# A change to a kernel

A Trainium2 kernel in Tile. Each change is traced through the code before it is run; then its result is given, and at the end why.

## The inputs

From the reference program:

~~~python
D_MODEL = 1024
BATCH = 1
SEQ = 256
DEPTH = 1
D_A = D_MODEL
CONV_A = 31
D_B = D_MODEL
CONV_B = 3
SPLITS = (D_A, 2 * D_A, 2 * D_A + D_B, 2 * D_A + 2 * D_B, 2 * D_A + 3 * D_B,
          2 * D_A + 3 * D_B + D_MODEL)
N_IN = 2 * D_A + 3 * D_B + 2 * D_MODEL
N_EXPERTS = 32
TOP_K = 4
D_FF = D_MODEL
SWIGLU_LIMIT = 7.0
SWIGLU_ALPHA = 1.702
EXPERT_BLOCK = 256
DEEPNORM_ALPHA = (2.0 * DEPTH) ** 0.25
DEEPNORM_BETA = (8.0 * DEPTH) ** -0.25
LN_EPS = 1e-5
kernel_name = "hybrid_conformer_shortconv_moe_deepnorm_adaln"
_first_inputs = setup_inputs
_narrow_inputs = setup_inputs
~~~

The reference program's inputs, by name, type and shape:

~~~text
x: float32 [1, 256, 1024]
c: float32 [1, 1024]
ada_w: float32 [1, 1024, 6144]
ada_b: float32 [1, 6144]
w_in: float32 [1, 1024, 7168]
b_in: float32 [1, 7168]
conv_a_w: float32 [1, 31, 1024]
conv_a_b: float32 [1, 1024]
ln_a_g: float32 [1, 1024]
ln_a_b: float32 [1, 1024]
conv_b_w: float32 [1, 3, 1024]
w_pa: float32 [1, 1024, 1024]
b_pa: float32 [1, 1024]
w_pb: float32 [1, 1024, 1024]
w_o: float32 [1, 1024, 1024]
ln1_g: float32 [1, 1024]
ln1_b: float32 [1, 1024]
router_w: float32 [1, 1024, 32]
router_b: float32 [1, 32]
w1: float32 [1, 32, 1024, 2048]
b1: float32 [1, 32, 2048]
w2: float32 [1, 32, 1024, 1024]
b2: float32 [1, 32, 1024]
ln2_g: float32 [1, 1024]
ln2_b: float32 [1, 1024]
~~~

## The kernel

This version passes the check below. Parts that the changes do not touch are left out, as marked.

~~~python
import numpy as np
from contextlib import ExitStack
import concourse.bass as bass
import concourse.tile as tile
from concourse import mybir
from concourse.masks import make_identity
from concourse._compat import with_exitstack
F32 = mybir.dt.float32
F32R = mybir.dt.float32r
BF16 = mybir.dt.bfloat16
I32 = mybir.dt.int32
AF = mybir.ActivationFunctionType
ALU = mybir.AluOpType
AX = mybir.AxisListType
PSUM = bass.MemoryType.PSUM
ENG = mybir.EngineType
D = 1024
SEQ = 256
KT = D // 128
NT = SEQ // 128
NE = 32
# ... lines 22 to 24 left out
SLOT = 32
NUNIT = SEQ // SLOT
KSTEP = 4
MAIN = 5
ALPHA = 2.0 ** 0.25
EPS = 1e-5
LIMIT = 7.0
SW_ALPHA = 1.702
BIG = 3.0e38
WBUFS = 12
XBUFS = 5
_PK = [("b_in", 56), ("conv_a_w", 8 * CONV_A), ("conv_a_b", 8), ("ln_a_g", 8),
       ("ln_a_b", 8), ("conv_b_w", 8 * CONV_B), ("b_pa", 8), ("router_w", 8 * NE)]
OFF = {}
_o = 0
for _n, _w in _PK:
# ... lines 41 to 46 stand in the diff
    n = int(np.prod(shape))
    a = tile_[:, off:off + (n // 2 if dtype == BF16 else n)]
    if dtype != F32:
        a = a.bitcast(dtype)
    if len(shape) == 1:
        return a
    return a.rearrange("p (a b) -> p a b", a=shape[0])
class Banks:
    def __init__(self, banks):
        self.banks, self.n = banks, 0
    def tile(self, shape, dtype, name=None, tag=None):
        self.n += 1
        a = self.banks[self.n % len(self.banks)][0:shape[0], 0:int(np.prod(shape[1:]))]
        if len(shape) == 2:
            return a
        names = "abc"[:len(shape) - 1]
# ... lines 63 to 69 stand in the diff
    keep = ctx.enter_context(tc.tile_pool(name="keep", bufs=1))
    state = {"pools": [wpool] * WBUFS, "n": 0}
    def wtile():
        pool = state["pools"][state["n"] % len(state["pools"])]
        state["n"] += 1
        return pool.tile([128, 2048], F32, name="wchunk")
    def wload(src):
        w = wtile()
        if len(src.shape) == 3:
            nc.sync.dma_start(w.rearrange("p (k f) -> p k f", k=src.shape[1]), src)
        else:
            nc.sync.dma_start(w, src)
        return w
    pc_ = keep.tile([128, 56], F32, name="pc_")
    nc.sync.dma_start(pc_, cond)
    c_in, ada_b = pc_[:, 0:8], pc_[:, 8:56]
    b1c = keep.tile([128, NE * 16], F32, name="b1c")
    identf = keep.tile([128, 128], F32, name="identf")
    make_identity(nc, identf)
    identb = keep.tile([128, 128], BF16, name="identb")
    nc.vector.tensor_copy(identb, identf)
    slot_id = keep.tile([128, 2, 4, SLOT], F32, name="slot_id")
    nc.gpsimd.iota(slot_id, pattern=[[SLOT, 2], [0, 4], [1, SLOT]], base=1, channel_multiplier=0,
                   allow_small_or_imprecise_dtypes=True)
    tri = keep.tile([128, 128], BF16, name="tri")
    onesb = keep.tile([128, 128], BF16, name="onesb")
    nc.vector.memset(onesb, 1.0)
    epsc = keep.tile([128, 1], F32, name="epsc")
    nc.vector.memset(epsc, EPS)
    modT = keep.tile([128, 48], F32, name="modT")
    rb = keep.tile([128, NE], F32, name="rb")
    csr = keep.tile([128, KT, 32], F32, name="csr")
    posm = keep.tile([128, NT, NE], F32, name="posm")
    gates = keep.tile([128, NT, NE], F32, name="gates")
    gpart = keep.tile([128, NT, NE, 3], BF16, name="gpart")
# ... lines 105 to 110 stand in the diff
            enumerate((KT * SEQ, KT * (PADA + SEQ), KT * SEQ, 1024))]
    nx = _view(slot[0], (NT, D))
    cv = _view(slot[0], (KT, SEQ))
    ya = _view(slot[1], (KT, PADA + SEQ))
    u32 = _view(slot[2], (KT, SEQ))
    yb = _view(slot[2], (KT, SEQ))
    mT = _view(slot[2], (KT, SEQ))
    X = _view(slot[1], (NT, D))
    n1 = _view(slot[0], (NT, D))
    acc = _view(slot[0], (NT, D))
    g2b, ln2g, ln2b = _view(slot[2], (D,)), _view(slot[2], (D,), D), _view(slot[3], (D,))
    npart = [_view(slot[2], (NT, D), 0, BF16), _view(slot[2], (NT, D), 1024, BF16), _view(slot[3], (NT, D), 0, BF16)]
    for t in range(NT):
        nc.sync.dma_start(nx[:, t, :], x[t * 128:(t + 1) * 128, :])
    def ln_stats(pool, pieces, tag):
        st = pool.tile([128, len(pieces), 6], F32, name=f"st{tag}")
        for i, p in enumerate(pieces):
# ... lines 128 to 138 left out
    def split(hi, lo, src, eng):
        nc.scalar.copy(hi, src)
        eng.tensor_tensor(lo, src, hi.bitcast(F32), op=ALU.subtract)
    def ada_mm(pp, v, ch):
        pm = pp.tile([128, 128], F32, name="pm", tag="c")
        for kh in range(2):
            w = wload(ada_w[4 * v + 2 * ch + kh])
# ... lines 146 to 151 left out
    def ada_out(pp, sm, v, ch, pm, bias=0.0):
        ms = sm.tile([128, 2, 128], F32, name="ms", tag="sg")
        nc.scalar.copy(ms[:, 0, :], pm)
# ... lines 155 to 157 left out
        nc.vector.scalar_tensor_tensor(modT[:, i:i + 4], pt[:, :, 0], bias, ada_b[:, i:i + 4], op0=ALU.add, op1=ALU.add)
    def ada2_mm(pp, v):
        pm = pp.tile([128, 2, 128], F32, name="pm2", tag="c")
        for q in range(4):
            w = wload(ada_w[4 * v + q])
# ... lines 163 to 168 left out
    def ada2_out(pp, sm, v, pm, bias=0.0):
        ms = sm.tile([128, 2, 128], F32, name="ms", tag="sg")
        nc.scalar.copy(ms, pm)
# ... lines 172 to 175 left out
        nc.vector.scalar_tensor_tensor(modT[:, i:i + 8].rearrange("p (g c) -> p c g", c=2), pt[:, :, :, 0], bias,
                                       ada_b[:, i:i + 8].rearrange("p (g c) -> p c g", c=2), op0=ALU.add, op1=ALU.add)
    def bcast_vec(pp, v, dst):
        for h in range(2):
            pb = pp.tile([128, 4, 128], F32, name="pb", tag="c")
            for k in range(4):
                c = 8 * v + 4 * h + k
                nc.tensor.matmul(pb[:, k, :], modT[:, c:c + 1].to_broadcast([128, 128]), identf, start=True, stop=True)
            nc.scalar.copy(dst[:, h * 512:(h + 1) * 512], pb.rearrange("p k c -> p (k c)"))
    xstack = ctx.enter_context(ExitStack())
    with ExitStack() as p1:
        sm = p1.enter_context(tc.tile_pool(name="sm", bufs=2))
# ... lines 188 to 196 left out
        psm = p1.enter_context(tc.tile_pool(name="psm", bufs=4, space=PSUM))
# ... lines 198 to 200 left out
        nc.vector.tensor_copy(csr, cs[:, :, None].to_broadcast([128, KT, 32]))
# ... lines 202 to 214 left out
        uh = fr.tile([128, KT, SEQ], F32R, name="uh")
        ul = fr.tile([128, KT, SEQ], F32R, name="ul")
        yh = fry.tile([128, KT, SEQ], F32R, name="yh")
        yl = fry.tile([128, KT, SEQ], F32R, name="yl")
        for h in range(2):
            pm0, pm1 = ada_mm(psm, 0, h), ada_mm(psm, 1, h)
            ada_out(psm, sm, 0, h, pm0)
            ada_out(psm, sm, 1, h, pm1, 1.0)
            if h == 1:
                nc.sync.dma_start(pk, packed)
            for kt in range(4 * h, 4 * h + 4):
                nc.scalar.activation(u32[:, kt, 0:128], tps[0, h][:, kt % 4, :], AF.Identity,
                                     bias=modT[:, kt:kt + 1], scale=modT[:, 8 + kt:9 + kt])
                nc.vector.tensor_scalar(u32[:, kt, 128:256], tps[1, h][:, kt % 4, :], modT[:, 8 + kt:9 + kt],
                                        modT[:, kt:kt + 1], op0=ALU.mult, op1=ALU.add)
# ... lines 230 to 233 left out
        def conv_taps(b):
            def first(b):
                nc.vector.tensor_scalar(cv[:, b, :], ya[:, b, 0:SEQ], par("conv_a_w", b * CONV_A),
                                        par("conv_a_b", b), op0=ALU.mult, op1=ALU.add)
            def tap(b, k):
                nc.vector.scalar_tensor_tensor(cv[:, b, :], ya[:, b, k:k + SEQ], par("conv_a_w", b * CONV_A + k),
                                               cv[:, b, :], op0=ALU.mult, op1=ALU.add)
            for bb in (b - 1, b):
                conv.append(lambda bb=bb: first(bb))
            for k in range(1, CONV_A):
                for bb in (b - 1, b):
                    conv.append(lambda bb=bb, k=k: tap(bb, k))
# ... lines 246 to 248 left out
        def ev_gate(dst):
            def f(b, ps, bias):
                nc.scalar.activation(dst[:, b % 2, :], ps, AF.Sigmoid, bias=bias)
            return f
        def ev_copy(dst):
            def f(b, ps, bias):
                nc.scalar.activation(dst[:, b % 2, :], ps, AF.Identity, bias=bias)
            return f
        def ev_aval(gate):
            def f(b, ps, bias):
                nc.vector.scalar_tensor_tensor(ya[:, b, PADA:], ps, bias, gate[:, b % 2, :], op0=ALU.add, op1=ALU.mult)
# ... lines 260 to 297 left out
        def section_y(src, c, ev):
            for j in range(2):
                items.append(("blk", src[c], j, 2 * c + j, (yh, yl), ev, None))
        def hook(f):
            items.append(("hook", f))
        def aux():
            return sm.tile([128, 2, SEQ], F32, name="aux")
# ... lines 305 to 317 left out
        hook(lambda: cell.__setitem__("pm2", ada2_mm(psm, 2)))
        for c in range(4):
            hook(lambda c=c: cell.__setitem__(("b", c), aux()))
            section(Z_GB, c, lazy(ev_gate, ("b", c)))
            if c == 0:
                hook(lambda: ada2_out(psm, sm, 2, cell["pm2"]))
            section_y(w_pb, c, lazy(ev_pb, ("b", c)))
        def ln_mean():
            drain(10000)
            onesd = sm.tile([128, 128], F32, name="onesd", bufs=1)
            nc.gpsimd.memset(onesd, 1.0 / D)
            pmu = psm.tile([128, SEQ], F32, name="pmu", tag="c")
# ... lines 330 to 332 left out
        def ln_center(b0, b1):
            for b in range(b0, b1):
                nc.vector.tensor_tensor(cv[:, b, :], cv[:, b, :], cell["pmu"], op=ALU.subtract)
                sq = sm.tile([128, SEQ], F32, name="sq", tag="t1", bufs=4)
                nc.scalar.activation(sq, cv[:, b, :], AF.Square)
                cell["sq", b] = sq
        def ln_var(b0, b1):
            if b0 == 0:
                cell["pvar"] = psm.tile([128, SEQ], F32, name="pvar", tag="c")
            for b in range(b0, b1):
                nc.tensor.matmul(cell["pvar"], cell["onesd"], cell["sq", b], start=(b == 0), stop=(b == KT - 1))
        def ln_rstd():
            rs = sm.tile([128, SEQ], F32, name="rs", tag="rr", bufs=3)
            v = sm.tile([128, SEQ], F32, name="rv", tag="rr", bufs=3)
            t_ = sm.tile([128, SEQ], F32, name="rt", tag="rr", bufs=3)
            nc.vector.tensor_scalar(v, cell["pvar"], EPS, None, op0=ALU.add)
            nc.vector.tensor_scalar(rs.bitcast(I32), v.bitcast(I32), 1, None, op0=ALU.logical_shift_right)
            nc.vector.tensor_scalar(rs.bitcast(I32), rs.bitcast(I32), -1, 0x5f3759df, op0=ALU.mult, op1=ALU.add)
            for _ in range(3):
                nc.vector.tensor_tensor(t_, rs, rs, op=ALU.mult)
                nc.vector.scalar_tensor_tensor(t_, t_, -0.5, v, op0=ALU.mult, op1=ALU.mult)
                nc.vector.scalar_tensor_tensor(rs, t_, 1.5, rs, op0=ALU.add, op1=ALU.mult)
            cell["rs"] = rs
        def ln_norm(b0, b1):
            for b in range(b0, b1):
                nc.vector.tensor_tensor(cv[:, b, :], cv[:, b, :], cell["rs"], op=ALU.mult)
            for b in range(b0, b1):
                nc.vector.tensor_scalar(cv[:, b, :], cv[:, b, :], par("ln_a_g", b), par("ln_a_b", b),
                                        op0=ALU.mult, op1=ALU.add)
        def ln_silu(b0, b1):
            for b in range(b0, b1):
                sg = sm.tile([128, SEQ], F32, name="sgm", tag="t1", bufs=4)
                nc.scalar.activation(sg, cv[:, b, :], AF.Sigmoid)
                nc.vector.tensor_tensor(cv[:, b, :], cv[:, b, :], sg, op=ALU.mult)
                cell["sg", b] = sg
        def ln_split(b0, b1):
            for b in range(b0, b1):
# ... lines 370 to 379 left out
        hook(lambda: cell.__setitem__("pm3", ada2_mm(psm, 3)))
        section(Z_GA, 2, ev_zga)
        hook(lambda: ada2_out(psm, sm, 3, cell["pm3"]))
# ... lines 383 to 387 left out
        hook(lambda: cell.__setitem__("pm4", ada2_mm(psm, 4)))
        hook(lambda: ln_silu(4, 8))
        hook(lambda: ln_split(4, 8))
        hook(lambda: ada2_out(psm, sm, 4, cell["pm4"], 1.0))
        for c in range(4):
            section_y(w_pa, c, ev_pa)
        blks = [it for it in items if it[0] == "blk"]
# ... lines 395 to 397 left out
        def prepare(n):
            if n >= len(blks):
                return
            _, src, j, b, ops, ev, sec = blks[n]
            if j == 0:
                loaded["w"] = wload(src)
# ... lines 404 to 407 left out
        for it in items:
            if it[0] == "hook":
                it[1]()
                continue
            _, src, j, b, (rh, rl), ev, sec = it
            hi, lo = ready.pop(n)
            ps = psz.tile([128, SEQ], F32, name="zps", tag="z")
# ... lines 415 to 420 left out
            ev(b, ps, par("b_in", sec * 8 + b) if sec is not None else None)
# ... lines 422 to 425 left out
        g1b = _view(slot[3], (D,))
        lnw = _view(slot[2], (2, D))
# ... lines 428 to 431 left out
        def prep_wo(n):
# ... lines 433 to 435 left out
            if kh == 0:
                wo["w"] = wload(w_o[c])
            pool = pcs if n % 4 < 2 else wop
            hi = pool.tile([128, 4, 256], F32R, name="whi")
            lo = pool.tile([128, 4, 256], F32R, name="wlo")
            split(hi, lo, wo["w"].rearrange("p (k c) -> p k c", k=KT)[:, 4 * kh:4 * kh + 4, :],
                  nc.vector if n < 2 or n % 4 == 3 else nc.gpsimd)
            wo[n] = hi, lo
        for n in range(3):
            prep_wo(n)
        bcast_vec(psm, 2, g1b)
        nc.gpsimd.dma_start(X, x.rearrange("(t p) d -> p t d", p=128))
# ... lines 448 to 453 stand in the diff
            for kh in range(2):
                hi, lo = wo.pop(2 * c + kh)
                for t in range(NT):
                    ts_ = slice(t * 128, (t + 1) * 128)
                    for k in range(4):
                        kt = 4 * kh + k
                        nc.tensor.matmul(ps[t], uh[:, kt, ts_], hi[:, k, :], start=(kt == 0), stop=False)
                        nc.tensor.matmul(ps[t], ul[:, kt, ts_], hi[:, k, :], start=False, stop=False)
                        nc.tensor.matmul(ps[t], uh[:, kt, ts_], lo[:, k, :], start=False, stop=(kt == KT - 1))
                prep_wo(2 * c + kh + 3)
            cs_ = slice(c * 256, (c + 1) * 256)
            gy = [sm.tile([128, 256], F32, name="gy", tag="t1", bufs=4) for t in range(NT)]
            steps = [lambda t: nc.vector.tensor_tensor(gy[t], ps[t], g1b[:, cs_], op=ALU.mult),
                     lambda t: nc.vector.scalar_tensor_tensor(X[:, t, cs_], X[:, t, cs_], ALPHA, gy[t],
                                                              op0=ALU.mult, op1=ALU.add),
                     lambda t: nc.vector.bn_stats(stats[t][:, c, :], X[:, t, cs_])]
# ... lines 470 to 479 left out
        pm5 = ada2_mm(psm, 5)
        wstack.close()
        xpool = xstack.enter_context(tc.tile_pool(name="xpool", bufs=XBUFS, side="right", reuse_waits="tile"))
        late = p1.enter_context(tc.tile_pool(name="late", bufs=1, reuse_waits="tile"))
        u2T = late.tile([128, KT, SEQ], F32, name="u2T")
# ... lines 485 to 490 left out
        HS = [slice(0, 512), slice(512, 1024)]
        def stats_u(t):
            for h in range(2):
                nc.vector.bn_stats(st2[t][:, h, :], X[:, t, HS[h]])
# ... lines 495 to 498 left out
        def u2_a(t):
            for h in range(2):
                if t == 0:
                    nc.scalar.activation(n1[:, t, HS[h]], X[:, t, HS[h]], AF.Identity, bias=nb2[t], scale=rs2[t])
                else:
                    nc.vector.tensor_scalar(n1[:, t, HS[h]], X[:, t, HS[h]], rs2[t], nb2[t], op0=ALU.mult, op1=ALU.add)
# ... lines 505 to 508 left out
        def u2_b(t, h, eng):
            for k in range(4):
                kt = 4 * h + k
                dst = u2T[:, kt, t * 128:(t + 1) * 128]
                if eng is nc.scalar:
                    nc.scalar.activation(dst, tpn[t, h][:, k, :], AF.Identity, bias=modT[:, 24 + kt:25 + kt],
                                         scale=modT[:, 32 + kt:33 + kt])
                else:
                    nc.vector.tensor_scalar(dst, tpn[t, h][:, k, :], modT[:, 32 + kt:33 + kt],
                                            modT[:, 24 + kt:25 + kt], op0=ALU.mult, op1=ALU.add)
        def x1_a(h):
            nc.vector.scalar_tensor_tensor(X[:, 0, HS[h]], X[:, 0, HS[h]], mvr[0][:, 0:1], lnw[:, 0, HS[h]],
# ... lines 521 to 526 left out
        for h in range(2):
            nc.scalar.activation(X[:, 1, HS[h]], X[:, 1, HS[h]], AF.Identity, bias=nbr, scale=rsr[1])
            nc.gpsimd.tensor_tensor(X[:, 1, HS[h]], X[:, 1, HS[h]], lnw[:, 0, HS[h]], op=ALU.mult)
        for h in range(2):
            nc.vector.scalar_tensor_tensor(X[:, 0, HS[h]], X[:, 0, HS[h]], rsr[0], lnw[:, 1, HS[h]],
                                           op0=ALU.mult, op1=ALU.add)
        stats_u(0)
        nc.scalar.activation(rs2[0], mv2[0][:, 1:2], AF.Sqrt, bias=epsc)
        nc.vector.tensor_tensor(X[:, 1, HS[0]], X[:, 1, HS[0]], lnw[:, 1, HS[0]], op=ALU.add)
        scale_u(0)
        u2_a(0)
        nc.vector.tensor_tensor(X[:, 1, HS[1]], X[:, 1, HS[1]], lnw[:, 1, HS[1]], op=ALU.add)
# ... lines 539 to 544 left out
        nc.scalar.copy(npart[0][:, 0, :], n1[:, 0, :])
        u2_b(1, 0, nc.vector)
        u2_b(1, 1, nc.scalar)
        pl = psm.tile([128, SEQ], F32, name="pl", tag="c")
        for kt in range(KT):
            g = kt % 4
            nc.tensor.matmul(pl[32 * g:32 * g + 32, :], par("router_w", kt * NE, NE), u2T[:, kt, :],
# ... lines 552 to 556 left out
        ls = sm.tile([128, SEQ], F32, name="ls", bufs=1)
        nc.scalar.copy(ls, pl)
        sub(nc.vector, n1[:, 1, :], n1[:, 1, :], npart[0][:, 1, :])
        nc.scalar.copy(npart[1][:, 0, :], n1[:, 0, :])
        nc.scalar.copy(npart[1][:, 1, :], n1[:, 1, :])
        sub(nc.gpsimd, npart[2][:, 0, :], n1[:, 0, :], npart[1][:, 0, :])
        ada2_out(psm, sm, 5, pm5)
        NP = NE + 4
        for t in range(NT):
            plt = psm.tile([128, 4, NE], F32, name="plt", tag="c")
            nc.tensor.transpose(plt.rearrange("p g e -> p (g e)"), ls[:, t * 128:(t + 1) * 128], identf)
            l4 = sm.tile([128, NE], F32, name="l4")
            nc.vector.tensor_reduce(l4, plt.rearrange("p g e -> p e g"), axis=AX.X, op=ALU.add)
            nc.vector.tensor_tensor(lg[:, t, 0:NE], l4, rb, op=ALU.add)
# ... lines 571 to 573 left out
        for t in range(NT):
            rp = sm.tile([128, NP], F32, name="rp")
            nc.vector.match_replace(rp, m8s[t], lg[:, t, :], -BIG)
            rps.append(rp)
        for t in range(NT):
            nc.vector.tensor_tensor(sel[:, t, :], rps[t][:, 0:NE], lg[:, t, 0:NE], op=ALU.not_equal)
        pc = psm.tile([128, NT + 1, NE], F32, name="pc", tag="c")
        nc.tensor.matmul(pc[:, 0, :], tri, sel[:, 0, :], start=True, stop=True)
        nc.tensor.matmul(pc[:, 1, :], onesb, sel[:, 0, :], start=True, stop=False)
        nc.tensor.matmul(pc[:, 1, :], tri, sel[:, 1, :], start=False, stop=True)
        nc.tensor.matmul(pc[:, 2, :], onesb, sel[:, 0, :], start=True, stop=False)
        nc.tensor.matmul(pc[:, 2, :], onesb, sel[:, 1, :], start=False, stop=True)
# ... lines 586 to 591 stand in the diff
            nc.vector.tensor_scalar(dl, lg[:, t, 0:NE], m8s[t][:, 4:5], 0.0, op0=ALU.subtract, op1=ALU.min)
            sg = sm.tile([128, NE], F32, name="esg")
            nc.scalar.activation(sg, dl, AF.Sigmoid)
            om = sm.tile([128, NE], F32, name="eom")
            nc.vector.tensor_scalar(om, sg, -1.0, 1.0, op0=ALU.mult, op1=ALU.add)
            nc.vector.reciprocal(om, om)
            nc.vector.tensor_tensor(sg, sg, om, op=ALU.mult)
            ssum = sm.tile([128, 1], F32, name="ssum")
            nc.vector.scalar_tensor_tensor(sg, sg, 1.0, sel[:, t, :], op0=ALU.mult, op1=ALU.mult, accum_out=ssum)
            nc.vector.reciprocal(ssum, ssum)
            nc.vector.tensor_scalar(gates[:, t, :], sg, ssum, None, op0=ALU.mult)
        gr = sm.tile([128, NT, NE], F32, name="gr", bufs=1)
        nc.scalar.copy(gpart[:, :, :, 0], gates)
        nc.vector.tensor_tensor(gr, gates, gpart[:, :, :, 0], op=ALU.subtract)
        nc.scalar.copy(gpart[:, :, :, 1], gr)
        nc.vector.tensor_tensor(gpart[:, :, :, 2], gr, gpart[:, :, :, 1], op=ALU.subtract)
    with ExitStack() as p2:
        one = p2.enter_context(tc.tile_pool(name="one", bufs=1, reuse_waits="tile"))
        sm = p2.enter_context(tc.tile_pool(name="sm2", bufs=1, reuse_waits="tile"))
        psb = p2.enter_context(tc.tile_pool(name="psb", bufs=1, space=PSUM))
        state["pools"] = [wpool] * WBUFS + [xpool] * XBUFS
        state["n"] = 0
        ph = [psb.tile([128, 512], F32, name=f"ph{i}") for i in range(4)]
        py = [psb.tile([128, 512], F32, name=f"py{i}") for i in range(2)]
        px = psb.tile([128, 512], F32, name="px")
        pcm = psb.tile([128, 512], F32, name="pcm")
        ph.append(pcm)
        pcb = [py[0], py[1], px, pcm]
        spare = Banks([px, pcm])
        wide = (2, 2, 2, 2, 1, 1)
        dds = [one.tile([128, NT, n, 4 * SLOT], BF16, name=f"dd{i}") for i, n in enumerate(wide)]
        xts = [one.tile([128, KT, n, SLOT], F32, name=f"xt{i}") for i, n in enumerate((2, 2, 2, 1))]
        acts = [one.tile([128, 4, 2, SLOT], F32, name=f"act{i}") for i in range(MAIN)]
        ys = [one.tile([128, D], F32, name=f"ys{i}") for i in range(2)]
        cms = [one.tile([128, NT * 128], F32, name=f"cm{i}") for i in range(2)]
        nc.gpsimd.memset(ys[1], 0.0)
        yt = [one.tile([128, 256], F32, name=f"yt{i}") for i in range(2)]
        cm_extra = acts[2].rearrange("p a b c -> p (a b c)")
        g2g = one.tile([128, 256], F32, name="g2g")
        def place(e, u):
            i, at = (e % 2, e % 2) if u < 2 else (u // 2 * 2 + e % 2, 1 + u // 2)
            return dds[i][:, :, u % 2], xts[at][:, :, u % 2]
        def gather(e, i, at, u, n):
# ... lines 635 to 643 stand in the diff
            for kt in range(KT):
                for t in range(NT):
                    for c in range(3):
                        nc.tensor.matmul(pv[:, kt], npart[c][:, t, kt * 128:(kt + 1) * 128],
                                         dds[i][:, t, 0:n, 0:SLOT], start=(t == 0 and c == 0), stop=(t == 1 and c == 2))
            for op, v in ((ALU.mult, modT[:, 32:40]), (ALU.add, modT[:, 24:32])):
                xt = xts[at][:, :, 0:n]
                nc.vector.tensor_tensor(xt, pv if op is ALU.mult else xt,
                                        v[:, :, None, None].to_broadcast([128, KT, n, SLOT]), op=op)
            yield
        def up(e, u, w, kt, i, xt=None):
            if xt is None:
                xt = place(e, u)[1]
            for g in range(4):
                nc.tensor.matmul(ph[i][32 * g:32 * g + 32, :], xt[:, kt], w[kt][:, g * 512:(g + 1) * 512],
                                 start=(kt == 0), stop=(kt == KT - 1), skip_group_check=True)
        def turn(i, at):
            hs = xts[at].rearrange("p k u s -> p (k u s)")
            nc.scalar.copy(hs, ph[i])
# ... lines 663 to 681 stand in the diff
                m, r = 32, slice(32 * block, 32 * block + 32)
# ... lines 683 to 689 stand in the diff
            nc.scalar.copy(cm[r, :], pcm[r, 0:NT * 128])
            for kt in range(KT):
                for g in range(4):
                    o = (kt % 2) * 1024 + g * 256
# ... lines 694 to 699 stand in the diff
                nc.vector.scalar_tensor_tensor(out_, y[:, 0:256], gs, gain, op0=ALU.mult, op1=ALU.mult)
# ... lines 701 to 710 stand in the diff
                    nc.tensor.matmul(pcb[2 * t + h], cms[i][:, t * 128:(t + 1) * 128], ys[i][:, h * 512:h * 512 + 512],
                                     start=True, stop=True)
                    if dst is not None:
                        a = dst[:, t, h * 512:h * 512 + 512]
                        nc.vector.tensor_tensor(a, a, pcb[2 * t + h], op=ALU.add)
        def extra(e, w, n, u=MAIN):
            if u == NUNIT:
                return
            with tc.If(n > u * SLOT):
                i = 3 - e % 2
# ... lines 721 to 729 stand in the diff
                        r = slice(32 * g, 32 * g + 32)
                        nc.tensor.matmul(pcb[g][:, 0:256], cm_extra[r, t * 128:(t + 1) * 128], yt[0][r, :],
                                         start=True, stop=True)
                    for g in range(4):
                        a = acc[:, t, g * 256:(g + 1) * 256]
                        nc.vector.tensor_tensor(a, a, pcb[g][:, 0:256], op=ALU.add)
                extra(e, w, n, u + 1)
                if u == MAIN:
                    for _ in gather(e, 2 + e % 2, 2, 2, 2):
                        pass
        def nested(n, f, u=1):
            if u < MAIN:
                with tc.If(n > u * SLOT):
                    f(u)
                    nested(n, f, u + 1)
        def bias_term(b2c):
            gatesT = sm.tile([NE, NT, 128], F32, name="gatesT", tag="sg")
            for t in range(NT):
                pg = spare.tile([NE, 128], F32)
                nc.tensor.transpose(pg, gates[:, t, :], identf)
                nc.vector.tensor_copy(gatesT[:, t, :], pg)
            for half in range(2):
                hs_ = slice(half * 512, half * 512 + 512)
                for t in range(NT):
# ... lines 754 to 764 stand in the diff
                    pass
# ... lines 766 to 792 stand in the diff
                    if e % 4 == 0:
                        combine(0, acc)
                    with tc.If(ns[e - 1][0] > SLOT):
                        combine(1, acc)
                if kt % KSTEP == KSTEP - 1:
                    def more(u):
# ... lines 799 to 806 stand in the diff
                swiglu(e, 4)
            swiglu(e, 0)
            if not last:
                next(following)
                with tc.If(n > SLOT):
                    swiglu(e, 1)
                unit_down(e, 0, w)
                more_places(e + 1)
                def unit(u):
                    if u + 1 < 4:
                        with tc.If(n > (u + 1) * SLOT):
# ... lines 818 to 844 stand in the diff
        mo = [one.tile([128, 2], F32, name=f"mo{t}") for t in range(NT)]
        ro = [one.tile([128, 1], F32, name=f"ro{t}") for t in range(NT)]
        nbo = one.tile([128, 1], F32, name="nbo")
        HS = [slice(0, 512), slice(512, 1024)]
        combine(0, None)
        for t in range(NT):
            for h in range(2):
                a = X[:, t, HS[h]]
                nc.vector.tensor_tensor(a, a, pcb[2 * t + h], op=ALU.add)
# ... lines 854 to 859 left out
        for h in range(2):
            a = X[:, 0, HS[h]]
            nc.scalar.activation(a, a, AF.Identity, bias=nbo, scale=ro[0])
            nc.gpsimd.tensor_tensor(a, a, ln2g[:, HS[h]], op=ALU.mult)
        for h in range(2):
            a = X[:, 1, HS[h]]
            nc.vector.scalar_tensor_tensor(a, a, mo[1][:, 0:1], ln2g[:, HS[h]], op0=ALU.subtract, op1=ALU.mult)
            if h == 0:
                nc.vector.reciprocal(ro[1], ro[1])
        for h in range(2):
            for t in range(NT):
                a = X[:, t, HS[h]]
                if t:
                    nc.vector.scalar_tensor_tensor(a, a, ro[1], ln2b[:, HS[h]], op0=ALU.mult, op1=ALU.add)
                else:
                    nc.vector.tensor_tensor(a, a, ln2b[:, HS[h]], op=ALU.add)
                (nc.scalar if t else nc.sync).dma_start(out[t * 128:(t + 1) * 128, HS[h]], a)
def _chunks(w, cols):
    n = w.shape[1] // cols
    return np.ascontiguousarray(w.reshape(KT, 128, n, cols).transpose(2, 1, 0, 3)).reshape(n, 128, KT * cols)
def _cols(v):
    return v.reshape(-1, 128).T
def kernel(**inputs):
    import concourse.bacc as bacc
    from concourse.bass_utils import run_bass_kernel_spmd
    a = {k: np.asarray(v) for k, v in inputs.items()}
    pieces = {
# ... lines 887 to 893 left out
        "router_w": a["router_w"][0].reshape(KT, 128, NE).transpose(1, 0, 2).reshape(128, -1),
    }
    b1 = a["b1"][0].reshape(NE, 4, 4, 128).transpose(3, 0, 2, 1).reshape(128, -1)
    aw = a["ada_w"][0]
    ada = np.concatenate([
        _chunks(aw[:, :2 * D], 512).reshape(4, 128, 2, 2048).transpose(0, 2, 1, 3).reshape(8, 128, 2048),
        aw[:, 2 * D:].reshape(4, 2, 128, 4, D).transpose(3, 0, 2, 1, 4).reshape(16, 128, 2048)])
    arrays = {
        "x": a["x"][0],
        "cond": np.concatenate([_cols(a["c"][0]), _cols(a["ada_b"][0])], axis=1),
        "packed": np.concatenate([pieces[n] for n, _ in _PK], axis=1),
        "ada_w": ada,
        "w_in": _chunks(a["w_in"][0], 256),
        "w_pa": _chunks(a["w_pa"][0], 256),
        "w_pb": _chunks(a["w_pb"][0], 256),
        "w_o": _chunks(a["w_o"][0], 256),
        "ln1": np.concatenate([a["ln1_g"], a["ln1_b"]]),
        "ln2": np.concatenate([a["ln2_g"], a["ln2_b"]]),
        "router_b": a["router_b"],
        "w1": a["w1"][0],
# ... lines 914 to 919 stand in the diff
    for name, v in arrays.items():
        v = np.ascontiguousarray(v)
        feed[f"in_{name}_dram"] = v
        args.append(nc.dram_tensor(f"in_{name}_dram", v.shape, mybir.dt.from_np(v.dtype), kind="ExternalInput").ap())
    o = nc.dram_tensor("out_0_dram", (1, SEQ, D), F32, kind="ExternalOutput").ap()
    with tile.TileContext(nc) as tc:
        mixer_moe_kernel(tc, *args, o[0])
    r = run_bass_kernel_spmd(nc, [feed], core_ids=[0])
    return r.results[0]["out_0_dram"]
~~~

## The check

Each version is built for the chip and then run in the instruction-level simulator with its race detector on. The run must end, and the outputs must be finite and agree with the reference within bounds. A version can fail by a data race, a semaphore race, a deadlock, NaN or inf, wrong values, a read of memory that it has not written, or a refusal by the build. The simulator fills memory that was never written with NaN and refuses most reads of bytes that still belong to an earlier tile. Tile gives a tile its slot at its first write; tiles of one tag take their slots in the order in which the code first writes them, while other ready work may be reordered; a deadlock over slots is found when the kernel is built.

## Change 1, to the kernel above

~~~diff
--- before.py
+++ after.py
@@ -41,6 +41,18 @@
     OFF[_n] = _o
     _o += _w
 NPK = _o
+FIXED = 2
+_RANKS = [NE - FIXED - 1, NE - FIXED - 2]
+for _i in range((NE - FIXED - 2) // 2):
+    _RANKS += [_i, NE - FIXED - 3 - _i]
+def _plan():
+    e = np.arange(NE, dtype=np.float32)
+    free = e >= FIXED
+    mul, add = np.where(free, NE, 0), np.where(free, NE - 1 - e, -1)
+    rank_at = np.concatenate([np.full(FIXED, -1), _RANKS])
+    fixed = np.diag(np.where(free, 0, 1))
+    rows = [np.broadcast_to(v, (NE, NE)) for v in (mul, add, rank_at)] + [fixed]
+    return np.concatenate(rows + [v[:, None] for v in (mul, add, e)], axis=1).astype(np.float32)
 A_VAL, A_GATE, GB, GC, HB, Z_GA, Z_GB = range(7)
 CONV_STEP = {A_VAL: 5, A_GATE: 5, GC: 4, HB: 2, GB: 5, Z_GB: 6, None: 6, Z_GA: 6}
 def _view(tile_, shape, off=0, dtype=F32):
@@ -63,7 +75,7 @@
         return a.rearrange(f"p ({' '.join(names)}) -> p {' '.join(names)}",
                            **{c: shape[k + 1] for k, c in enumerate(names)})
 @with_exitstack
-def mixer_moe_kernel(ctx, tc, x, cond, packed, ada_w, w_in, w_pa, w_pb, w_o, ln1, ln2, router_b, w1, b1, w2, b2, out):
+def mixer_moe_kernel(ctx, tc, x, cond, packed, ada_w, w_in, w_pa, w_pb, w_o, ln1, ln2, router_b, w1, b1, w2, b2, plan, out):
     nc = tc.nc
     ctx.enter_context(tc.manual_schedule())
     wpool = ctx.enter_context(tc.tile_pool(name="wpool", bufs=WBUFS))
@@ -105,6 +117,13 @@
     counts = keep.tile([128, NE], I32, name="counts")
     lg = keep.tile([128, NT, NE + 4], F32, name="lg")
     nc.gpsimd.memset(lg, BIG)
+    plan_ = keep.tile([NE, 4 * NE + 3], F32, name="plan_")
+    cf = keep.tile([NE, NE], F32, name="cf")
+    cc = keep.tile([NE, 1], F32, name="cc")
+    oc = keep.tile([128, 2, NE], I32, name="oc")
+    pos_c = [keep.tile([128, NT], F32, name=f"pos{i}") for i in range(2)]
+    gate_c = [keep.tile([128, NT, 3], BF16, name=f"gate{i}") for i in range(2)]
+    b1_c = [keep.tile([128, 16], F32, name=f"b1_{i}") for i in range(2)]
     m8s = [keep.tile([128, 8], F32, name=f"m8_{t}") for t in range(NT)]
     sel = keep.tile([128, NT, NE], BF16, name="sel")
     slot = [keep.tile([128, n], F32, name=f"slot{i}") for i, n in
@@ -448,6 +467,7 @@
         for i in range(2):
             nc.gpsimd.dma_start(lnw[:, i, :], ln1[i:i + 1, :].to_broadcast([128, D]))
         nc.gpsimd.dma_start(b1c, b1)
+        nc.gpsimd.dma_start(plan_, plan)
         nc.gpsimd.dma_start(rb, router_b.to_broadcast([128, NE]))
         for c in range(4):
             ps = [psz.tile([128, SEQ], F32, name=f"yps{t}", tag="z") for t in range(NT)]
@@ -586,6 +606,11 @@
         sub(nc.vector, npart[2][:, 1, 0:512], n1[:, 1, 0:512], npart[1][:, 1, 0:512])
         nc.vector.tensor_tensor(posm, pc[:, 0:NT, :], sel, op=ALU.mult)
         nc.vector.tensor_copy(counts, pc[:, NT, :])
+        nc.scalar.copy(cf, pc[0:NE, NT, :])
+        pcc = psm.tile([NE, 1], F32, name="pcc", tag="c")
+        for t in range(NT):
+            nc.tensor.matmul(pcc, sel[:, t, :], onesb[:, 0:1], start=(t == 0), stop=(t == NT - 1))
+        nc.scalar.copy(cc, pcc)
     def softmax(sm):
         for t in range(NT):
             dl = sm.tile([128, NE], F32, name="dl")
@@ -635,9 +660,9 @@
             for t in range(NT):
                 dst = dds[i][:, t, 0:n].rearrange("p u (g s) -> p u g s", g=4)
                 if u == 0:
-                    nc.vector.tensor_scalar(dst, slot_id[:, 0:n], posm[:, t, e:e + 1], None, op0=ALU.is_equal)
+                    nc.vector.tensor_scalar(dst, slot_id[:, 0:n], pos_c[e % 2][:, t:t + 1], None, op0=ALU.is_equal)
                 else:
-                    nc.vector.tensor_scalar(dst, slot_id[:, 0:n], float(u * SLOT), posm[:, t, e:e + 1],
+                    nc.vector.tensor_scalar(dst, slot_id[:, 0:n], float(u * SLOT), pos_c[e % 2][:, t:t + 1],
                                             op0=ALU.add, op1=ALU.is_equal)
             yield
             pv = px[:, 0:KT * n * SLOT].rearrange("p (k u s) -> p k u s", k=KT, u=n)
@@ -663,19 +688,19 @@
             pt = ph[i].rearrange("p (f g s) -> p f g s", f=4, g=4)
             for f in range(4):
                 nc.tensor.transpose(pt[:, f].rearrange("p g s -> p (g s)"), hs[:, f * 128:(f + 1) * 128], identf)
-        def swiglu(e, i):
+        def swiglu(e, i, to=None):
             pt = ph[i].rearrange("p (f g s) -> p f g s", f=4, g=4)
             hb = sm.tile([128, 4, 4, SLOT], F32, name="hb")
             glu, lin = hb[:, :, 0:2, :], hb[:, :, 2:4, :]
-            b1v = b1c[:, e * 16:e * 16 + 16].rearrange("p (f g) -> p f g", f=4)[:, :, :, None].to_broadcast([128, 4, 4, SLOT])
+            b1v = b1_c[e % 2].rearrange("p (f g) -> p f g", f=4)[:, :, :, None].to_broadcast([128, 4, 4, SLOT])
             nc.vector.tensor_tensor(hb, pt, b1v, op=ALU.add)
             nc.vector.tensor_scalar(glu, glu, LIMIT, None, op0=ALU.min)
             sg = sm.tile([128, 4, 2, SLOT], F32, name="sg")
             nc.scalar.activation(sg, glu, AF.Sigmoid, scale=SW_ALPHA)
             nc.vector.tensor_scalar(lin, lin, LIMIT, -LIMIT, op0=ALU.min, op1=ALU.max)
             nc.vector.scalar_tensor_tensor(lin, lin, 1.0, glu, op0=ALU.add, op1=ALU.mult)
-            nc.vector.tensor_tensor(acts[i], lin, sg, op=ALU.mult)
-        def down(e, dd, w, i, to, cm, block=None, gain=None):
+            nc.vector.tensor_tensor(acts[i if to is None else to], lin, sg, op=ALU.mult)
+        def down(e, dd, w, i, to, cm, block=None, gain=None, then=None):
             act, y, out_, m = acts[i], py[i % 2], yt[i % 2], 128
             r = slice(0, 128)
             if block is not None:
@@ -683,7 +708,7 @@
             for t in range(NT):
                 nc.tensor.matmul(pcm[r, t * 128:(t + 1) * 128], dd[:, t, 0:m], identb, start=True, stop=True)
             for t in range(NT):
-                nc.tensor.matmul(pcm[:, NT * 128:NT * 128 + 3], dd[:, t], gpart[:, t, e, :],
+                nc.tensor.matmul(pcm[:, NT * 128:NT * 128 + 3], dd[:, t], gate_c[e % 2][:, t, :],
                                  start=(t == 0), stop=(t == NT - 1))
             gs = sm.tile([128, 1], F32, name="gs")
             nc.vector.tensor_reduce(gs, pcm[:, NT * 128:NT * 128 + 3], axis=AX.X, op=ALU.add)
@@ -694,6 +719,8 @@
                     nc.tensor.matmul(y[32 * g:32 * g + 32, 0:256], act[:, kt % 4, kt // 4, :],
                                      w[8 + kt // 2][:, o:o + 256], start=(kt == 0), stop=(kt == KT - 1),
                                      skip_group_check=True)
+            if then:
+                then()
             if gain is None:
                 nc.scalar.activation(out_, y[:, 0:256], AF.Copy, scale=gs)
             else:
@@ -701,10 +728,10 @@
             if block is not None:
                 for g in range(4):
                     nc.vector.tensor_copy(to[r, g * 256:(g + 1) * 256], out_[32 * g:32 * g + 32, :])
-        def unit_down(e, u, w, gain=None):
+        def unit_down(e, u, w, gain=None, then=None):
             if u == 1:
                 nc.vector.memset(cms[1], 0.0)
-            down(e, place(e, u)[0], w, u, ys[u > 0], cms[u > 0], (u - 1) if u else e % 4, gain)
+            down(e, place(e, u)[0], w, u, ys[u > 0], cms[u > 0], (u - 1) if u else e % 4, gain, then)
         def combine(i, dst):
             for t in range(NT):
                 for h in range(2):
@@ -721,9 +748,9 @@
                 for _ in gather(e, i, 2, u, 1):
                     pass
                 for kt in range(KT):
-                    up(e, u, w, kt, 0, xts[2][:, :, 0])
-                turn(0, 2)
-                swiglu(e, 0)
+                    up(e, u, w, kt, 3, xts[2][:, :, 0])
+                turn(3, 2)
+                swiglu(e, 3, 0)
                 down(e, dds[i][:, :, 0], w, 0, None, cm_extra)
                 for t in range(NT):
                     for g in range(4):
@@ -754,11 +781,53 @@
                     pa = spare.tile([128, 512], F32)
                     nc.tensor.matmul(pa, gatesT[:, t, :], b2c[:, hs_], start=True, stop=True)
                     nc.vector.tensor_tensor(acc[:, t, hs_], acc[:, t, hs_], pa, op=ALU.add)
-        def count(e, engines):
-            return nc.values_load(counts[0:1, e:e + 1], engines=engines, min_val=0, max_val=SEQ,
-                                  skip_runtime_bounds_check_because="an expert has at most all tokens")
+        def value(a, top, engines):
+            return nc.values_load(a, engines=engines, min_val=0, max_val=top,
+                                  skip_runtime_bounds_check_because="an expert, or how many tokens it has")
         def counts_of(e):
-            return count(e, (ENG.PE, ENG.Activation, ENG.DVE)), count(e, (ENG.PE,))
+            a = counts[0:1, e:e + 1] if e < FIXED else oc[0:1, 1, e:e + 1]
+            if e >= FIXED:
+                which[e] = value(oc[0:1, 0, e:e + 1], NE - 1, (ENG.DVE,))
+            return value(a, SEQ, (ENG.PE, ENG.Activation, ENG.DVE)), value(a, SEQ, (ENG.PE,))
+        def fetch_positions(e):
+            i = e if e < FIXED else which[e]
+            nc.vector.tensor_copy(pos_c[e % 2], posm[:, :, bass.ds(i, 1)].rearrange("p t a -> p (t a)"))
+        def fetch(e):
+            i = e if e < FIXED else which[e]
+            nc.vector.tensor_copy(gate_c[e % 2], gpart[:, :, bass.ds(i, 1), :].rearrange("p t a c -> p (t a) c"))
+            nc.vector.tensor_copy(b1_c[e % 2], b1c[:, bass.ds(i * 16, 16)])
+        def weights(e):
+            if e < FIXED:
+                i, n = e, value(counts[0:1, e:e + 1], SEQ, (ENG.SP,)) if e else None
+            else:
+                i, n = (value(oc[0:1, v, e:e + 1], (NE - 1, SEQ)[v], (ENG.SP,)) for v in range(2))
+            w = []
+            for k in range(12):
+                if k < KT:
+                    src = w1[bass.ds(i, 1), k * 128:(k + 1) * 128, :].rearrange("a p f -> p a f")
+                else:
+                    src = w2[bass.ds(i, 1), (k - KT) * 256:(k - KT + 1) * 256, :].rearrange("a (k p) f -> p (a k) f", p=128)
+                t = wtile()
+                always = e == 0 or e == 1 and k < WBUFS + XBUFS - 12
+                nc.sync.dma_start(t.rearrange("p (k f) -> p k f", k=src.shape[1]), src, cond=None if always else n > 0)
+                w.append(t)
+            return w
+        def rank():
+            mul, add, at, fixed = (plan_[:, i * NE:(i + 1) * NE] for i in range(4))
+            kr = sm.tile([NE, NE], F32, name="kr")
+            kc = sm.tile([NE, 1], F32, name="kc")
+            rk = sm.tile([NE, 1], F32, name="rk")
+            nc.vector.tensor_tensor(kr, cf, mul, op=ALU.mult)
+            nc.vector.tensor_scalar(kc, cc, plan_[:, 4 * NE:4 * NE + 1], plan_[:, 4 * NE + 1:4 * NE + 2],
+                                    op0=ALU.mult, op1=ALU.add)
+            nc.vector.tensor_tensor(kr, kr, add, op=ALU.add)
+            nc.vector.tensor_scalar(kr, kr, kc, None, op0=ALU.is_gt)
+            nc.vector.tensor_reduce(rk, kr, axis=AX.X, op=ALU.add)
+            nc.vector.scalar_tensor_tensor(kr, at, rk, fixed, op0=ALU.is_equal, op1=ALU.add)
+            po = spare.tile([128, 2, NE], F32)
+            for i, v in enumerate((plan_[:, 4 * NE + 2:4 * NE + 3], cc)):
+                nc.tensor.matmul(po[:, i, :], v.to_broadcast([NE, 128]), kr, start=True, stop=True)
+            nc.vector.tensor_copy(oc, po)
         def more_places(e):
             with tc.If(ns[e][0] > 2 * SLOT):
                 for _ in gather(e, 2 + e % 2, 2, 2, 2):
@@ -766,27 +835,40 @@
                 with tc.If(ns[e][0] > 4 * SLOT):
                     for _ in gather(e, 4 + e % 2, 3, 4, 1):
                         pass
+        which = {}
+        fetch_positions(0)
         start = gather(0, 0, 0, 0, 2)
         next(start)
         nc.vector.tensor_tensor(npart[2][:, 1, 512:], n1[:, 1, 512:], npart[1][:, 1, 512:], op=ALU.subtract)
         next(start)
         nc.gpsimd.memset(acc, 0.0)
         ns = {0: counts_of(0)}
+        rank()
         more_places(0)
+        ns[1] = counts_of(1)
         for e in range(NE):
             last = e == NE - 1
             n, npe = ns[e]
-            w = [wload(w1[e, k * 128:(k + 1) * 128, :]) for k in range(KT)]
-            w += [wload(w2[e, c * 256:(c + 1) * 256, :].rearrange("(k p) f -> p k f", p=128)) for c in range(4)]
+            w = weights(e)
             if e == 2:
                 b2w = wtile()
                 nc.sync.dma_start(b2w[0:NE, 0:D], b2)
             if not last:
+                fetch_positions(e + 1)
                 following = gather(e + 1, (e + 1) % 2, (e + 1) % 2, 0, 2)
                 next(following)
             if e == 0:
                 softmax(sm)
+                fetch(0)
             extra(e, w, n)
+            if last:
+                bcast_vec(spare, 5, g2b)
+                for g in range(4):
+                    r = slice(32 * g, 32 * g + 32)
+                    nc.vector.tensor_copy(g2g[r, :], g2b[r, g * 256:(g + 1) * 256])
+                nc.vector.tensor_tensor(ys[0][0:96, :], ys[0][0:96, :], g2b[0:96, :], op=ALU.mult)
+                for i, dst in enumerate((ln2g, ln2b)):
+                    nc.sync.dma_start(dst, ln2[i:i + 1, :].to_broadcast([128, D]))
             for kt in range(KT):
                 up(e, 0, w, kt, 0)
                 if e and kt == 1:
@@ -799,8 +881,8 @@
                         for k in range(kt - KSTEP + 1, kt + 1):
                             up(e, u, w, k, u)
                     nested(npe, more)
-                if kt == 5 and not last:
-                    ns[e + 1] = counts_of(e + 1)
+                if kt == 5 and e + 2 < NE:
+                    ns[e + 2] = counts_of(e + 2)
             turn(0, e % 2)
             nested(n, lambda u: turn(u, 2 if u % 2 else e % 2))
             with tc.If(n > 4 * SLOT):
@@ -818,27 +900,22 @@
                             swiglu(e, u + 1)
                     unit_down(e, u, w)
                 nested(n, unit)
+                fetch(e + 1)
             else:
-                bcast_vec(spare, 5, g2b)
-                for g in range(4):
-                    r = slice(32 * g, 32 * g + 32)
-                    nc.vector.tensor_copy(g2g[r, :], g2b[r, g * 256:(g + 1) * 256])
-                for t in range(NT):
-                    nc.vector.tensor_tensor(acc[:, t, :], acc[:, t, :], g2b, op=ALU.mult)
-                for t in range(NT):
-                    nc.vector.scalar_tensor_tensor(X[:, t, :], X[:, t, :], ALPHA, acc[:, t, :],
-                                                   op0=ALU.mult, op1=ALU.add)
-                nc.vector.tensor_tensor(ys[0][0:96, :], ys[0][0:96, :], g2b[0:96, :], op=ALU.mult)
-                for i, dst in enumerate((ln2g, ln2b)):
-                    nc.sync.dma_start(dst, ln2[i:i + 1, :].to_broadcast([128, D]))
                 def unit(u):
                     if u < 4:
                         swiglu(e, u)
-                    unit_down(e, u, w, g2g)
+                    unit_down(e, u, w)
                 with tc.If(n > SLOT):
                     nested(n, unit)
-                    combine(1, X)
-                unit_down(e, 0, w, g2g)
+                    combine(1, acc)
+                def fold():
+                    for t in range(NT):
+                        nc.vector.tensor_tensor(acc[:, t, :], acc[:, t, :], g2b, op=ALU.mult)
+                    for t in range(NT):
+                        nc.vector.scalar_tensor_tensor(X[:, t, :], X[:, t, :], ALPHA, acc[:, t, :],
+                                                       op0=ALU.mult, op1=ALU.add)
+                unit_down(e, 0, w, g2g, fold)
             if e == 3:
                 bias_term(b2w[0:NE, 0:D])
         so = [one.tile([128, 2, 6], F32, name=f"so{t}") for t in range(NT)]
@@ -914,6 +991,7 @@
         "b1": b1,
         "w2": a["w2"][0],
         "b2": a["b2"][0],
+        "plan": _plan(),
     }
     nc = bacc.Bacc("TRN2", target_bir_lowering=False, num_devices=1)
     feed, args = {}, []
~~~

### Trace

1. Hunks in diff order.
- `_plan()`: host table of shape [32, 4·32+3]; `_RANKS` has 30 entries.
- Signature and `arrays` gain `plan`.
- New `keep` tiles: `plan_`, `cf`, `cc`, `oc`, `pos_c`, `gate_c`, `b1_c`.
- GpSimd DMA into `plan_`; `cf` and `cc` copied from PSUM, new `pcc` under tag "c".
- `gather`, `swiglu`, `down` read `pos_c`, `b1_c`, `gate_c` at `e % 2`.
- `down` gains a `then` hook; `extra` moves from `ph[0]` to `ph[3]`.
- New `value`, `fetch_positions`, `fetch`, `weights` (predicated DMAs), `rank`; `counts_of` has a changed body.
- Counts are loaded two trips ahead.
- Last trip: the `g2b` set-up moves before `up`, and `fold` moves into `unit_down`.

2. Table. `_RANKS` = [29, 28] + pairs (i, 27−i) for i = 0..13: 0,27,1,26,…,13,14. That covers ranks 0..29 once each, and `rank_at` has 2+30 = 32 entries. Columns come to 4·32+3 = 131, equal to `plan_`. `plan` sits after `b2` in both the signature and `arrays`.

3. `rank()`. Row p, column j: `kr` = count_j·32 + (31−j) for free j, and −1 for fixed j. `kc` is the same key for p. `pc[:, 2, :]` holds the totals on every partition (`onesb` stationary), so `cf` is right. `pcc` = selᵀ·ones is [32,1] with bf16 on both operands.
Keys are distinct and at most 256·32+29, exact in fp32. For free p, `rk` lies in 0..29. For fixed p, `kc` = −1, so `rk` = 30, which matches no entry of `at`; `fixed` supplies the diagonal. `kr` ends as a permutation matrix.
`po[:, 0, e]` is the expert id and `po[:, 1, e]` its count. Both matmuls carry `start=True` and write disjoint columns. The Trainium skill, page "PSUM — Partial Sum Buffer", states that the first-matmul flag clears bits and not data, so column block 0 survives. The broadcast stationary operand is [32,128] fp32, all operands starting at partition 0.

4. Which bank is `po`? `Banks.tile` increments first, so index 1, `pcm`, whose first use by `down` comes later in program order. `plan_` is written in phase 1 and read here; all `keep` tiles.

5. PSUM tag "c" has `bufs=4`. `pcc` is written after `pc`. `pc` is read by the `posm` product, the `counts` copy and the `cf` copy, none of which depends on `pcc`. No slot cycle forms.

6. First writes of the double buffers.
- `pos_c[0]`: `fetch_positions(0)` precedes `gather(0, …)` and `more_places(0)`.
- Trip e writes `pos_c[(e+1)%2]`, then the gather of e+1 reads it. `extra(e)` reads `pos_c[e%2]`, last written in trip e−1. `more_places(e+1)` reads (e+1)%2. Both are intact.
- `fetch(0)` follows `softmax(sm)`, the writer of `gpart`, and precedes `extra(0)`.
- `fetch(e+1)` closes trip e and writes the other parity. Trip 30 fetches for 31.
- `which[e+2]` is set at `kt == 5` of trip e. `fetch_positions(2)` in trip 1 finds `which[2]` from trip 0. `ns[31]` is set in trip 29. `rank()` precedes every read of `oc`.
- The slices stay in range: `bass.ds(i * 16, 16)` ends at 31·16+16 = 512 = `NE * 16`.

7. `extra` on `ph[3]`. It runs before the trip's `up` calls, and its group opens with `start=(kt == 0)`. `turn(3, 2)` copies out, then `swiglu(e, 3, 0)` writes `acts[0]`, which `down(…, 0, …)` reads. `ph[3]` is rewritten with a fresh start later if unit 3 is live. The indices agree.

8. Last trip. `g2b`, `ln2g`, `ln2b` alias `slot[2]` and `slot[3]`, which hold `npart`. Does a reader of `npart` follow the moved writes? `more_places(31)` ran in trip 30. `extra(31)`, with its gathers, stands before `if last:`. The last trip has no `following`. So every gather precedes the overwrite, and the tile tracking orders them.
`ys[0][0:96]` holds positions 28, 29, 30, all written by the end of trip 30, and is scaled once. Block 3 receives gain `g2g`. The `e % 4 == 0` combine does not fire at 31.
Units 1–4 now run without gain into `acc`, and `fold` then scales `acc` by `g2b`. `fold` comes after the `If` that holds `combine(1, acc)`, so the sum is complete. The kt == 1 combine for position 30 also precedes it.
`bcast_vec` takes `px` and `pcm` from `spare`, while `py[0]` and `ph[0]` are untouched.

9. Predicated weights. `cond=None if always else n > 0`. `always` parses as `e == 0 or (e == 1 and k < 5)`. That gives 12+5 = 17 = `WBUFS + XBUFS` unconditional loads, one for each turn of the 17-entry pool cycle. An expert with count 0 skips its twelve loads.
The readers are not conditional: `up(e, 0, w, kt, 0)` and `unit_down(e, 0, w)` run on every trip. With a skipped load they read `w[kt]` whose slot holds an earlier chunk.

10. Is the value harmless? With no tokens `dd` is all zero, `posm` being 0 against `slot_id` from 1. Then `gs` = 0 and the `cm` block is 0. The stale weights are finite and the clamps bound `act`, so the contribution is 0·finite. The odd case is `b2w`, written only on `[0:NE, 0:D]`. It is tile 36 of the cycle (12·3), index 36 mod 17 = 2, a `wpool` slot already filled earlier, so its remainder is finite too. No NaN arises on this path.

11. Is the read itself refused? Each `wtile()` is a new tile, and its only writer is the predicated DMA. If that DMA moves nothing, the bytes still come from an earlier tile, and the check refuses most reads of such bytes. Whether a skipped DMA hands the bytes to the new tile, the Trainium skill does not say.
The refusal also needs a count of 0. There are 256·4 = 1024 assignments over 32 experts, a mean of 32. The input generator is left out, so no zero count can be shown from the printed lines. With every count positive, all loads run and the question is void.

12. Registers. Most trips add one DVE value and two SP values, loaded per trip; `which[e+2]` lives about two trips. Few are live at once. SBUF growth in `keep` is about 1.2 KiB per partition (524+128+4+256+16+24+128 = 1080 bytes before padding); the total cannot be formed.

13. Weighing. The index, alias and ordering checks of steps 2–8 close on printed lines. The one open fault is the read of a skipped weight tile (step 11), possible only with an empty expert; a build refusal over space or dynamic slices ranks after it. The riskiest new access is `up` reading `w[kt]` behind `cond=n > 0`; the `always` line keeps the data finite, and positive counts remove the case. The forecast is a pass, with the stale read as the main alternative.

Verdict before the run: it passes the check (chance of passing: 60 in 100).

### Result

The version read memory that it had not written, or went out of bounds.

~~~text
RuntimeError: Attempt to read data for sbuf tensor wchunk_5152 (id: 436) accessed memory that's potentially conflicting with
  - wchunk_3932 (line 87, id: 386)
~~~

## Trying a fix

Step 11 found this: `wchunk_5152` (id 436) is read after its predicated DMA moved nothing, while its bytes still belong to `wchunk_3932` (id 386), created at line 87, the `pool.tile` of `wtile`. Reusing 17 tile objects keeps both the skipping and the ownership.

~~~diff
--- before.py
+++ after.py
@@ -83,7 +83,13 @@
     state = {"pools": [wpool] * WBUFS, "n": 0}
     def wtile():
-        pool = state["pools"][state["n"] % len(state["pools"])]
+        n, ring = state["n"], state.get("ring")
         state["n"] += 1
-        return pool.tile([128, 2048], F32, name="wchunk")
+        if ring is not None and n >= len(state["pools"]):
+            return ring[n % len(ring)]
+        pool = state["pools"][n % len(state["pools"])]
+        t = pool.tile([128, 2048], F32, name="wchunk")
+        if ring is not None:
+            ring.append(t)
+        return t
     def wload(src):
         w = wtile()
@@ -637,4 +643,5 @@
         state["pools"] = [wpool] * WBUFS + [xpool] * XBUFS
         state["n"] = 0
+        state["ring"] = []
         ph = [psb.tile([128, 512], F32, name=f"ph{i}") for i in range(4)]
         py = [psb.tile([128, 512], F32, name=f"py{i}") for i in range(2)]
~~~

The 12 + 5 unconditional loads fill all 17 tiles completely, so a later skipped load leaves finite bytes of the same tile, multiplied by zero gates and places. Each pool holds exactly its `bufs` tiles, so space does not grow. Rewrites wait for earlier readers as slot reuse did. The new risk is dependency handling across predicated DMAs and `If` blocks; a race or a wrong value behind the first fault could also show. A pass is more likely. Chance of passing: 77 in 100.

The patched version passed the check.

The run confirms that with `state["ring"]` the ownership conflict is gone and no race or wrong value shows behind it; the patched version was not run on a chip. The patch only quiets the check: a skipped load is still skipped, and `up` and `unit_down` still multiply the older weights in the same 17 slots. It gives up no part of the change, and the printed code shows no other predicated load to mend.

## Why change 1 failed

The rule comes from the check: most reads of bytes that still belong to an earlier tile are refused, whatever they hold. Before the change, `wload` filled every new tile of expert weights unconditionally. By the code the stale data is harmless: finite weights meet `gs` = 0 and a zero `cm` block, so likely only the checker objects (not run on a chip). That a count was 0 is inferred, not printed.

The trace in hindsight. Step 11 reached the fault and then let it go: "With every count positive, all loads run and the question is void." Step 13 took that branch: "positive counts remove the case". The mean of 32 says nothing about the smallest count. The printed change pointed the other way: `n > 0` saves loads only where empty experts occur, and `_RANKS`, starting `[NE - FIXED - 1, NE - FIXED - 2]`, puts the two least loaded of the thirty free experts, the likeliest of them to be empty, at positions 2 and 3.

Step 11 also left open whether a skipped DMA hands over the bytes. Here the skipped DMA moved nothing and wrote nothing, and the check's rule then refused the read.

Step 13 says that the `always` line keeps the data finite; that is true, but it does not settle ownership. Step 9's "An expert with count 0 skips its twelve loads" holds only from position 2 on: by the `always` line position 0 skips none and position 1 at most seven. The rest of step 9 and step 10 hold: the unconditional loads fill all 17 slots, and that is what lets the patched version reuse the tiles without meeting NaN.

To carry over. Where a change predicates the only DMA into a freshly allocated tile, check whether its readers carry the same condition. If they do not, treat the skipped case as live unless printed inputs exclude it, since finite stale data does not satisfy the ownership check.
